# A change to a kernel

A Trainium2 kernel in Tile. Each change is traced through the code before it is run; then its result is given, and at the end why.

## The inputs

From the reference program:

~~~python
D_MODEL = 1024
BATCH = 1
SEQ = 1024
DEPTH = 1
DEC_BATCH = 8
DEC_SEQ = 4
PAST_LEN = 8192
PAGE_SIZE = 128
RET_HEADS = 4
RET_DK = D_MODEL // 8
RET_DV = 2 * RET_DK
RET_QK = RET_HEADS * RET_DK
RET_V = RET_HEADS * RET_DV
RET_CHUNK = 128
ROPE_BASE = 10000.0
SG_GROUPS = 4
SG_GW = D_MODEL // 8
SG_W = SG_GROUPS * SG_GW
SG_CHUNK = 128
X_HEADS = 4
X_DH = D_MODEL // 8
X_W = X_HEADS * X_DH
MEM_LEN = 256
N_BRANCH = 3
D_FF = 2816
CONV_W = 3
EPS = 1e-6
IN_WIDTHS = (RET_QK, RET_QK, RET_V, RET_V, SG_W, SG_W, X_W, N_BRANCH * D_MODEL)
IN_COLS = sum(IN_WIDTHS)
kernel_name = "retention_sgu_memxattn_convffn_step"
F32 = jnp.float32
_first_inputs = setup_inputs
_narrow_inputs = setup_inputs
~~~

The reference program's inputs, by name, type and shape:

~~~text
x_prompt: float32 [1, 1024, 1024]
x_sample: float32 [8, 4, 1024]
mem_prompt: float32 [1, 256, 1024]
state_ret: float32 [1, 8, 4, 128, 256]
state_conv: float32 [1, 8, 2, 5632]
cache_mem_k: float32 [1, 8, 256, 4, 128]
cache_mem_v: float32 [1, 8, 256, 4, 128]
norm_mix_g: float32 [1, 1024]
w_in: float32 [1, 1024, 7680]
b_gate: float32 [1, 3072]
ret_gn_g: float32 [1, 4, 256]
sg_ln_g: float32 [1, 512]
sg_ws: float32 [1, 4, 128, 128]
sg_bs: float32 [1, 4, 128]
mem_norm_g: float32 [1, 1024]
w_mem_kv: float32 [1, 1024, 1024]
w_br_ret: float32 [1, 1024, 1024]
w_br_sg: float32 [1, 512, 1024]
w_br_x: float32 [1, 512, 1024]
w_o: float32 [1, 1024, 1024]
norm_ffn_g: float32 [1, 1024]
w_up: float32 [1, 1024, 5632]
conv_w: float32 [1, 3, 5632]
conv_b: float32 [1, 5632]
w_down: float32 [1, 2816, 1024]
norm_final_g: float32 [1024]
~~~

## The kernel

This version passes the check below. Parts that the changes do not touch are left out, as marked.

~~~python
from collections import deque
from contextlib import ExitStack
import concourse.bass as bass
import concourse.tile as tile
from concourse import mybir
from concourse._compat import with_exitstack
F32 = mybir.dt.float32
F32R = mybir.dt.float32r
AF = mybir.ActivationFunctionType
ALU = mybir.AluOpType
AX = mybir.AxisListType
P = 128
D = 1024
TP = 1024
NSAMP = 32
T = TP + NSAMP
CH = ((0, 384), (384, 384), (768, 288))
H = 4
DK = 128
DV = 256
MEM = 256
NUP = 44
NFF = 22
EPS = 1e-6
NSLOT = 40
# ... lines 26 to 39 stand in the diff
    o += [("gc", 0), ("gc", 1)]
    o += [("bs", j) for j in range(4)]
    for m in range(8):
        if m < 6:
            o += [("gc", m + 2)]
        if m % 2 == 0:
            o += [("bx", m // 2)]
    o += [("ga", m) for m in range(8)]
    o += [("br", m) for m in range(8)]
    o += [("wo", m) for m in range(8)]
# ... lines 50 to 60 left out
SLABS = slab_order()
@with_exitstack
def step_kernel(ctx: ExitStack, tc: tile.TileContext, xT, memT, wslab, cst, ident_d, rope, vec, sgc, sgm, sgs,
                sret, kc, vc, hist, yT, sretp, cstate, ckT, cv, srets, sgv):
    nc = tc.nc
    cp = ctx.enter_context(tc.tile_pool(name="cp", bufs=1))
    wp = ctx.enter_context(tc.tile_pool(name="wp", bufs=1))
    sp = ctx.enter_context(tc.tile_pool(name="sp", bufs=1))
    app = ctx.enter_context(tc.tile_pool(name="app", bufs=2, space=bass.MemoryType.PSUM))
    pctx = ctx.enter_context(ExitStack())
    mpp = pctx.enter_context(tc.tile_pool(name="mpp", bufs=2, space=bass.MemoryType.PSUM))
    dp = ctx.enter_context(tc.tile_pool(name="dp", bufs=1, space=bass.MemoryType.DRAM))
    def slot(name, dt=F32, shape=None):
        return sp.tile(shape or [P, T], dt, tag="S", name=name, bufs=NSLOT)
    def small(name, shape, bufs=2):
        return cp.tile(shape, F32, tag=name, name=name, bufs=bufs)
    def mp():
        return mpp.tile([P, 3, 512], F32, tag="mp", name="mp")
    def ap():
        return app.tile([P, 512], F32, tag="ap", name="ap")
    def dma(out, in_):
        nc.sync.dma_start(out=out, in_=in_)
    def mm(out, l, r, start=True, stop=True):
        nc.tensor.matmul(out=out, lhsT=l, rhs=r, start=start, stop=stop)
    def act(out, in_, func=AF.Identity, scale=1.0, bias=0.0, **kw):
        nc.scalar.activation(out=out, in_=in_, func=func, scale=scale, bias=bias, **kw)
    def vtt(out, a, b, op):
        nc.vector.tensor_tensor(out=out, in0=a, in1=b, op=op)
    def ptt(out, a, b, op):
        nc.gpsimd.tensor_tensor(out=out, in0=a, in1=b, op=op)
    def stt(out, a, s, b, op0, op1):
        nc.vector.scalar_tensor_tensor(out=out, in0=a, scalar=s, in1=b, op0=op0, op1=op1)
    def f(t):
        return t.bitcast(F32)
# ... lines 95 to 98 left out
    raws, hil, wst = {}, {}, {"d": 0, "p": 0, "live": 0}
    def w_dma():
        i = wst["d"]
        if i < len(SLABS) and i - wst["p"] < 2:
            t = wp.tile([P, 1024], F32, tag="wr", name="wr", bufs=2)
            dma(t, wslab[i])
            raws[i] = t
            wst["d"] += 1
    def w_prep():
        i = wst["p"]
# ... lines 109 to 132 stand in the diff
    def step():
        while gens:
            try:
                next(gens[0])
                return True
            except StopIteration:
                gens.popleft()
        return False
    wait = []
    def later(n, fn):
        wait.append([n, fn])
    def hook(w=1.0):
        for e in wait:
            e[0] -= 1
        while wait and wait[0][0] <= 0:
            wait.pop(0)[1]()
        rate[1] += rate[0] * w
        while rate[1] >= 1.0:
            rate[1] -= 1.0
            step()
    def drain():
        while step():
            pass
    def fm(key, ops, kbase=0, free=True, corder=False):
        hi, lo = w_get(key)
        hv = hi.rearrange("p (k c) -> p k c", c=P)
        lv = lo.rearrange("p (k c) -> p k c", c=P)
        ps = mp()
        n = len(ops)
        if corder:
            w_ahead()
            for c, (c0, w) in enumerate(CH):
                for k in range(n):
                    rh, rl = ops[k]
                    for i, (a, r) in enumerate(((hv, rh), (hv, rl), (lv, rh))):
                        mm(ps[:, c, 0:w], a[:, kbase + k, :], r[:, c0:c0 + w],
                           start=(k == 0 and i == 0), stop=(k == n - 1 and i == 2))
                    hook(1.0 / 3)
        else:
            for k in range(n):
                rh, rl = ops[k]
                for i, (a, r) in enumerate(((hv, rh), (hv, rl), (lv, rh))):
                    for c, (c0, w) in enumerate(CH):
                        mm(ps[:, c, 0:w], a[:, kbase + k, :], r[:, c0:c0 + w],
                           start=(k == 0 and i == 0), stop=(k == n - 1 and i == 2))
                if k == 0 or k == 3:
                    w_ahead()
                hook()
        if free:
            w_free(key)
        return ps
    def tm(keys, ops, evac):
        ws = [w_get(k) for k in keys]
        wv = [(a.rearrange("p (k c) -> p k c", c=256), b.rearrange("p (k c) -> p k c", c=256)) for a, b in ws]
        for t in range(9):
            if t % 3 == 0:
                ps = mp()
            M = P if t < 8 else NSAMP
            o = ps[0:M, t % 3, 0:256]
            for k in range(8):
                wh, wl = wv[k // 4]
                ah, al = ops[k]
                sl = slice(t * P, t * P + M)
                mm(o, ah[:, sl], wh[:, k % 4, :], start=(k == 0), stop=False)
                mm(o, ah[:, sl], wl[:, k % 4, :], start=False, stop=False)
                mm(o, al[:, sl], wh[:, k % 4, :], start=False, stop=(k == 7))
                if k == 3 and t < 8:
                    hook()
            if t % 3 == 2:
                for j in range(3):
                    u = t - 2 + j
                    evac(u, ps[0:P if u < 8 else NSAMP, j, 0:256])
            if t == 1:
                w_ahead()
            if t < 8:
# ... lines 208 to 260 stand in the diff
            dma(xr[k], xT[k])
        cosT = slot("cosT")
        sinT = slot("sinT")
        cB = slot("cB")
        dma(ident, ident_d)
# ... lines 266 to 302 stand in the diff
            sw = slot("sw")
            out = slot(name)
            for (a, b) in ((0, 64), (64, 0)):
                for o, i in zip(seg(sw), psv(ps)):
                    nc.scalar.copy(out=o[a:a + 64], in_=i[b:b + 64])
            for o, i, c in zip(seg(out), psv(ps), seg(cosT)):
                vtt(o, i, c, ALU.mult)
            ptt(sw, sw, sinT, ALU.mult)
            vtt(out, out, sw, ALU.add)
            return out
        def silu_evac(ps):
            th = slot("th")
            out = slot("silu")
            scaled(out, ps)
            act(th, out, AF.Tanh, scale=0.5)
            stt(out, th, 1.0, out, ALU.add, ALU.mult)
# ... lines 319 to 327 stand in the diff
            s0 = [slot("s0", shape=[P, 4, DV]) for _ in range(2)]
            for i in range(2):
                dma(s0[i], sret[h, :, 4 * i:4 * i + 4, :])
            qs = qt[:, TP:T]
            ks = kt[:, TP:T]
# ... lines 333 to 338 stand in the diff
                nc.vector.bn_stats(out=bs[0:M], in_=src)
# ... lines 340 to 346 stand in the diff
                rt = slot("rt")
                rts[p] = rt
                for i in range(2):
                    sl = slice((2 * p + i) * P, (2 * p + i + 1) * P)
                    mm(a[:, i * P:(i + 1) * P], kt[:, sl], qt[:, sl])
                for i in range(2):
                    sl = slice((2 * p + i) * P, (2 * p + i + 1) * P)
                    nc.tensor.transpose(a[:, 256 + i * P:256 + (i + 1) * P], kt[:, sl], ident)
                vtt(rt[:, 0:256].rearrange("p (a b) -> p a b", a=2), a[:, 0:256].rearrange("p (a b) -> p a b", a=2),
                    cB[:, CDM + h * P:CDM + (h + 1) * P].unsqueeze(1).to_broadcast([P, 2, P]), ALU.mult)
                act(rt[:, 256:512], a[:, 256:512], scale=cB[:, CKD + h:CKD + h + 1])
            def B(n):
# ... lines 359 to 371 left out
                S[0] = new
                norm_rows(a[:, 256:512], rt[:, 512 + i * DV:512 + (i + 1) * DV], P, cB[:, CEQ + h:CEQ + h + 1])
            def C(p):
                rt = rts.pop(p)
                a = ap()
                for e in range(2):
                    for i in range(2):
                        nc.tensor.transpose(a[:, e * 256 + i * P:e * 256 + (i + 1) * P],
                                            rt[:, 512 + i * DV + e * P:512 + i * DV + (e + 1) * P], ident)
                for e in range(2):
                    stt(ot[e][:, p * 256:(p + 1) * 256], a[:, e * 256:(e + 1) * 256],
                        vecs[:, VGN + 2 * h + e:VGN + 2 * h + e + 1], silu[e][:, p * 256:(p + 1) * 256],
# ... lines 384 to 402 stand in the diff
                    norm_rows(sc[0][0:32, 0:256], st[0:32, 512:768], 32, cB[0:32, CES + h:CES + h + 1])
# ... lines 404 to 410 stand in the diff
                if i % 2:
                    later(2, lambda: dma(srets[h, :, 4 * (i // 2):4 * (i // 2) + 4, :], t))
            def SD():
                a = ap()
                for e in range(2):
                    nc.tensor.transpose(a[:, e * 32:e * 32 + 32], st[0:32, 512 + e * P:512 + (e + 1) * P],
                                        ident[0:32, 0:32])
                for e in range(2):
                    stt(ot[e][:, TP:T], a[:, e * 32:e * 32 + 32],
                        vecs[:, VGN + 2 * h + e:VGN + 2 * h + e + 1], silu[e][:, TP:T], ALU.mult, ALU.mult)
# ... lines 421 to 429 left out
        mops = []
        mss = []
        scr = [dp.tile([P, T], F32, name=f"scr{i}") for i in range(16)]
        scx = [dp.tile([P, T], F32, name=f"scx{i}") for i in range(8)]
        def memprep():
# ... lines 435 to 441 left out
            for i in range(2):
                hi = slot("mh", F32R, [P, 4, MEM])
                lo = slot("ml", F32R, [P, 4, MEM])
                for k in range(4):
                    g = vecs[:, VMN + 4 * i + k:VMN + 4 * i + k + 1]
                    act(hi[:, k, :], mraw[i][:, k, :], scale=g)
                    stt(lo[:, k, :], mraw[i][:, k, :], g, f(hi[:, k, :]), ALU.mult, ALU.subtract)
                    mops.append((hi[:, k, :], lo[:, k, :]))
                    yield
                sq = slot("msq", shape=[P, 4, MEM])
                ptt(sq, mraw[i], mraw[i], ALU.mult)
                yield
                vtt(sq[:, 0:2, :], sq[:, 0:2, :], sq[:, 2:4, :], ALU.add)
                o = s[:, i * MEM:(i + 1) * MEM]
                vtt(o, sq[:, 0, :], sq[:, 1, :], ALU.add)
                if i:
                    vtt(s[:, 0:MEM], s[:, 0:MEM], o, ALU.add)
# ... lines 459 to 543 stand in the diff
        sgS = slot("sgS")
        dma(sgC[:, 0:640], sgc[:, 0:640])
        dma(sgW[:, 0:1024], sgc[:, 640:1664])
        dma(sgS[:, 0:160], sgm)
        dma(sgS[0:32, 256:384], sgs)
        vt = lambda t: vg[t // 2][:, t % 2, :] if t < 8 else sgS[0:32, 512:1024]
        def sg_setup():
            vtt(sgW[:, 0:512].rearrange("p (a b) -> p a b", a=4), sgW[:, 0:512].rearrange("p (a b) -> p a b", a=4),
                sgS[:, 0:128].unsqueeze(1).to_broadcast([P, 4, P]), ALU.mult)
            vtt(sgS[0:32, 256:384].rearrange("p (a b) -> p a b", a=4),
                sgS[0:32, 256:384].rearrange("p (a b) -> p a b", a=4),
                sgS[0:32, 128:160].unsqueeze(1).to_broadcast([32, 4, 32]), ALU.mult)
# ... lines 556 to 558 left out
        def ln_row(t):
            M = P if t < 8 else 32
# ... lines 561 to 596 left out
        def kc_load(h):
            if h < H:
                kcl[h] = [slot("kc", shape=[P, 4, MEM]) for _ in range(2)]
                for i in range(2):
                    dma(kcl[h][i], kc[h, :, 4 * i:4 * i + 4, :])
        def vc_load(h):
            if h < H:
                vcl[h] = [slot("vc", shape=[P, 4, 2, P]) for _ in range(2)]
                for i in range(2):
                    dma(vcl[h][i], vc[h, :, 4 * i:4 * i + 4])
        def xattn(h):
            KT, VM = ktv
            q = xq[h]
            kcs = kcl.pop(h)
            vcs = vcl.pop(h)
            ox = slot("ox")
# ... lines 613 to 619 stand in the diff
                sm = small("xsm", [P, 2])
                rc = small("xrc", [P, 2])
                nc.vector.tensor_reduce(out=mx[0:M, 0:n], in_=src, axis=AX.X, op=ALU.max, negate=True)
                for i in range(n):
                    act(dst[:, i, :], src[:, i, :], AF.Exp, bias=mx[0:M, i:i + 1], accum_out=sm[0:M, i:i + 1])
                nc.vector.reciprocal(out=rc[0:M, 0:n], in_=sm[0:M, 0:n])
                for i in range(n):
                    nc.vector.tensor_scalar(out=dst[:, i, :], in0=dst[:, i, :], scalar1=rc[0:M, i:i + 1],
                                            scalar2=None, op0=ALU.mult)
# ... lines 629 to 686 left out
        def reload(idx, dst):
            raw = {}
# ... lines 689 to 697 left out
        scale = float(DK) ** -0.5
        def sv_unit(fh):
            def sv_evac(t, o):
                act(vt(t)[:, fh * 256:(fh + 1) * 256], o, AF.Gelu_apprx_tanh,
                    scale=rtok[0:P if t < 8 else NSAMP, t:t + 1])
# ... lines 703 to 711 left out
        rate[0] = 1.0
# ... lines 713 to 738 left out
        drain()
        rate[0] = 0.5
# ... lines 741 to 743 left out
        drain()
        rate[0] = 0.0
# ... lines 746 to 751 left out
        rate[0] = 1.0
        for m in range(8):
            if m < 6:
                thc.append(gate(("gc", m + 2), 2, m + 2))
            drain()
# ... lines 757 to 759 left out
        raw = {}
# ... lines 761 to 772 left out
        rate[0] = 1.0
# ... lines 774 to 787 left out
        drain()
        mops = []
# ... lines 790 to 802 left out
        ssq = slot("ssq")
        for m in range(8):
            ps = fm(("wo", m), mops)
            x2 = xres.pop(m)
            for o, i in zip(seg(x2), psv(ps)):
                stt(o, i, 0.5, o, ALU.mult, ALU.add)
            hh, hl = slot("hh", F32R), slot("hl", F32R)
            g = vecs[:, VNF + m:VNF + m + 1]
            act(hh, x2, scale=g)
            stt(hl, x2, g, f(hh), ALU.mult, ALU.subtract)
            h2.append((hh, hl))
            dma(scx[m], x2)
            if m == 0:
                ptt(ssq, x2, x2, ALU.mult)
            else:
                sq = slot("sq")
                ptt(sq, x2, x2, ALU.mult)
# ... lines 820 to 833 stand in the diff
        coll = slot("coll", shape=[P, NUP, 18])
        hsl = slot("hist")
        dma(hsl[:, 0:NUP * 16], hist)
        hv_ = hsl[:, 0:NUP * 16].rearrange("p (m b j) -> p m b j", b=8, j=2)
        x2t = []
        def conv(mt, ps):
            z = slot("z")
            zs = small("zs", [P, 8, 6], 2)
            nc.gpsimd.memset(z[:, 0:2], 0.0)
            nc.gpsimd.tensor_copy(zs[:, :, 0:2], hv_[:, mt])
            vtt(z[:, 2:770].rearrange("p (a b) -> p a b", a=2), ps[:, 0:2, 0:384],
                rst[:, 0:768].rearrange("p (a b) -> p a b", a=2), ALU.mult)
# ... lines 846 to 852 left out
            def steps():
                act(c[:, 0:TP], z[:, 2:1026], scale=w(2), bias=b)
                act(cs, zs[:, :, 2:6], scale=w(2), bias=b)
                nc.gpsimd.tensor_copy(coll[:, mt, 0:2], z[:, 1024:1026])
                nc.gpsimd.tensor_copy(coll[:, mt, 2:18].rearrange("p (b j) -> p b j", b=8), zs[:, :, 4:6])
                yield
                for j in (1, 0):
                    stt(c[:, 0:TP], z[:, j:j + TP], w(j), c[:, 0:TP], ALU.mult, ALU.add)
                    stt(cs, zs[:, :, j:j + 4], w(j), cs, ALU.mult, ALU.add)
                    yield
            return c, steps()
        acts = {}
        def gated_act(j, ca, ga, cb, gb):
# ... lines 866 to 872 stand in the diff
                ps = fm(("up", j), h2)
                if j == 0:
                    early["ps"] = ps
                    ps = fm(("up", NFF), h2)
                    drain()
                    ca, ga = early["a"]
                    cb, gb = conv(NFF, ps)
                    for _ in ga:
                        pass
                    act(ca, ca, AF.Gelu_apprx_tanh)
                    gens.append(gated_act(j, ca, ga, cb, gb))
                    continue
                ca, ga = conv(j, ps)
# ... lines 886 to 891 left out
                drain()
                gens.append(gated_act(j, ca, ga, cb, gb))
        def dn_get(g):
            ws = []
            for j in (2 * g, 2 * g + 1):
                hi, lo = w_get(("dn", j))
                ws.append((hi.rearrange("p (k c) -> p k c", c=P), lo.rearrange("p (k c) -> p k c", c=P)))
            return ws
        def terms(g, ws):
            r = []
            for x in range(2):
                ah, al = acts[2 * g + x]
                r += [(ws[x][0], ah), (ws[x][0], al), (ws[x][1], ah)]
            return r
        def dn_free(g):
            for j in (2 * g, 2 * g + 1):
                w_free(("dn", j))
                del acts[j]
        def down(g):
            ws = dn_get(g)
            tr = terms(g, ws)
            for m in range(8):
                ps = mp()
                for i, (a, r) in enumerate(tr):
                    for c, (c0, w) in enumerate(CH):
                        mm(ps[:, c, 0:w], a[:, m, :], r[:, c0:c0 + w], start=(i == 0), stop=(i == 5))
                for o, i in zip(seg(x2t[m]), psv(ps)):
                    vtt(o, o, i, ALU.add)
                if m == 1:
                    w_ahead()
# ... lines 922 to 973 stand in the diff
    c = np.zeros((P, NC_), np.float32)
    dk = float(DK) ** -0.5
    blk = (np.arange(32)[:, None] // 4 == np.arange(32)[None, :] // 4)
    ti = np.arange(32) % 4
    bm = (np.arange(32)[:, None] // 4 == np.arange(8)[None, :])
    for h in range(H):
        e = np.exp(-(n + 1.0) * lg[h])
        c[:, CDM + h * P:CDM + (h + 1) * P] = np.where(n[None, :] >= n[:, None], e[:, None] * dk, 0.0)
        c[:, CKD + h] = np.exp((127.0 - n) * lg[h]) * dk
# ... lines 983 to 990 stand in the diff
    ang = (pos[None, :] * inv[:, None]).astype(np.float32).astype(np.float64)
    co, si = np.cos(ang), np.sin(ang)
    rope = np.stack([np.concatenate([co, co]), np.concatenate([-si, si])]).astype(np.float32)
    sgm = np.zeros((P, 160), np.float32)
    sgm[:, 0:128] = n[None, :] >= n[:, None]
    sgm[0:32, 128:160] = blk & (ti[None, :] >= ti[:, None])
    return c, rope, sgm
def _layout(np, i):
    a = {k: np.asarray(v) for k, v in i.items()}
    g = lambda k: a[k][0]
    x = np.concatenate([a["x_prompt"][0], a["x_sample"].reshape(NSAMP, D)], 0)
# ... lines 1002 to 1004 left out
    w_in, mkv = g("w_in"), g("w_mem_kv")
    col = {"q": 0, "k": 512, "v": 1024, "g": 2048, "su": 3072, "sv": 3584, "xq": 4096,
           "ga": 4608, "gb": 5632, "gc": 6656}
    S = np.empty((len(SLABS), P, 1024), np.float32)
    def ktile(w, rows, cols):
        return w[rows[0]:rows[1], cols[0]:cols[1]].reshape(-1, P, cols[1] - cols[0]).transpose(1, 0, 2).reshape(P, -1)
    for n, key in enumerate(SLABS):
        t = key[0]
        m = key[1]
        full = (0, 1024)
        c128 = (m * P, m * P + P)
# ... lines 1016 to 1022 stand in the diff
            S[n] = ktile(w_in, full, (col[t] + m * P, col[t] + m * P + P))
        elif t in ("bs", "bx"):
            w = g("w_br_sg") if t == "bs" else g("w_br_x")
            S[n, :, 0:512] = ktile(w, (0, 512), (2 * m * P, 2 * m * P + P))
            S[n, :, 512:1024] = ktile(w, (0, 512), (2 * m * P + P, 2 * m * P + 2 * P))
        elif t == "br":
            S[n] = ktile(g("w_br_ret"), full, c128)
        elif t == "wo":
            S[n] = ktile(g("w_o"), full, c128)
        elif t == "up":
            S[n] = ktile(g("w_up"), full, c128)
# ... lines 1034 to 1042 left out
    ws, bs = g("sg_ws"), g("sg_bs")
# ... lines 1044 to 1082 left out
~~~

## The check

Each version is built for the chip and then run in the instruction-level simulator with its race detector on. The run must end, and the outputs must be finite and agree with the reference within bounds. A version can fail by a data race, a semaphore race, a deadlock, NaN or inf, wrong values, a read of memory that it has not written, or a refusal by the build. The simulator fills memory that was never written with NaN and refuses most reads of bytes that still belong to an earlier tile. Tile gives a tile its slot at its first write; tiles of one tag take their slots in the order in which the code first writes them, while other ready work may be reordered; a deadlock over slots is found when the kernel is built. The race detector takes semaphore waits and drains, with what follows from them, as order. Queue order serves between TensorE's matmuls and transposes, except in the row-tile case below; on another engine it does not order a compute instruction's write after an earlier compute instruction's read, whatever the distance. It also counts as data races, when nothing orders them, two engines on one PSUM bank and 32-partition quadrant, reads included; two matmuls from different row tiles of one tiling mode into one bank and quadrant; and two Pool instructions in which different Q7 cores both read or both write the same 16 partitions, the cores being counted from each operand's start partition. A wait on an engine's compute instruction covers its earlier compute instructions. Most reads of SBUF or PSUM bytes last written under another tensor's name are refused, padding included.

## Change 1, to the kernel above

~~~diff
--- before.py
+++ after.py
@@ -26,14 +26,14 @@
 VNM, VMN, VBG, VGN, VNF, VFN = 0, 8, 16, 40, 48, 56
 VCW, VCB = 64, 64 + 3 * NUP
 NV = VCB + NUP
-CDM, CQM, CDS, CKD, CEQ, CKS, CES = 0, 512, 768, 896, 900, 904, 936
-NC_ = 940
+CDM, CQM, CDS, CKD, CEQ, CKS, CES, CKM = 0, 512, 768, 896, 900, 904, 908, 912
+NC_ = 920
 def slab_order():
     o = []
     for h in range(H):
         o += [("q", h), ("k", h), ("g", 2 * h), ("g", 2 * h + 1), ("v", h, 0), ("v", h, 1)]
-    o += [("km", m) for m in range(4)] + [("vm", j) for j in range(4)]
-    o += [("su", m) for m in range(4)]
+    o += [("su", 0), ("km", 0), ("km", 1), ("su", 1), ("km", 2), ("km", 3)]
+    o += [("su", 2), ("vm", 0, 0), ("vm", 0, 1), ("su", 3), ("vm", 1, 0), ("vm", 1, 1)]
     o += [("sv", 0, 0), ("sv", 0, 1), ("xq", 0), ("sv", 1, 0), ("sv", 1, 1)]
     o += [("xq", m) for m in range(1, 4)]
     o += [("gb", m) for m in range(8)]
@@ -109,24 +109,28 @@
         while wst["d"] <= i:
             w_dma()
         raw = raws.pop(i)
-        hi = wp.tile([P, 1024], F32R, tag="wh", name="wh", bufs=3)
-        lo = wp.tile([P, 1024], F32R, tag="wl", name="wl", bufs=3)
+        if i < len(SLABS) - 1:
+            hi = wp.tile([P, 1024], F32R, tag="wh", name="wh", bufs=3)
+            lo = wp.tile([P, 1024], F32R, tag="wl", name="wl", bufs=3)
+        else:
+            hi, lo = slot("whs", F32R, [P, 1024]), slot("wls", F32R, [P, 1024])
+            wst["live"] -= 1
         nc.scalar.copy(out=hi, in_=raw)
-        (vtt if i % 2 and SLABS[i][0] in ("km", "vm") else ptt)(lo, raw, f(hi), ALU.subtract)
+        (vtt if i < 2 or SLABS[i][0] in ("km", "vm") and i % 2 else ptt)(lo, raw, f(hi), ALU.subtract)
         hil[SLABS[i]] = (hi, lo)
         wst["p"] += 1
         wst["live"] += 1
         w_dma()
     def w_get(key):
         while key not in hil:
-            assert wst["live"] < 3, key
+            assert wst["live"] < 3 or key in SLABS[-1:], key
             w_prep()
         return hil[key]
     def w_free(key):
         del hil[key]
         wst["live"] -= 1
     def w_ahead():
-        if wst["live"] < 3 and wst["p"] < len(SLABS):
+        if wst["live"] < 3 and wst["p"] < len(SLABS) - 1:
             w_prep()
     gens = deque()
     rate = [0.0, 0.0]
@@ -208,53 +212,70 @@
                 hook()
         for k in keys:
             w_free(k)
-    def split(src, name):
+    def split(src, name, sub=ptt):
         hi = slot(name + "h", F32R)
         lo = slot(name + "l", F32R)
         nc.scalar.copy(out=hi, in_=src)
-        ptt(lo, src, f(hi), ALU.subtract)
+        sub(lo, src, f(hi), ALU.subtract)
         return hi, lo
     def tcols(j):
         return (j * P, P) if j < 8 else (TP, NSAMP)
-    def rstd_tok(ssq, js, dst):
-        js = list(js)
+    def rstd_cols(src, w, dst, s3, fine=False):
+        hi, lo = s3[:, 0:w], s3[:, w:2 * w]
+        nc.scalar.copy(out=hi, in_=src)
+        vtt(lo, src, f(hi), ALU.subtract)
+        yield
         a = ap()
-        for j in js:
-            c0, w = tcols(j)
-            mm(a[0:w, j:j + 1], ssq[:, c0:c0 + w], ones)
-        grp = [(P, [j for j in js if j < 8]), (NSAMP, [j for j in js if j == 8])]
-        for w, g in grp:
-            if g:
-                s = slice(g[0], g[-1] + 1)
-                nc.vector.tensor_scalar(out=dst[0:w, s], in0=a[0:w, s], scalar1=1.0 / D, scalar2=EPS,
-                                        op0=ALU.mult, op1=ALU.add)
-                ptt(dst[0:w, s], dst[0:w, s], nhalf[0:w, s], ALU.pow)
-    def rstd_bc(src, js, out=None):
-        a = ap()
-        js = list(js)
-        base = tcols(js[0])[0]
-        end = base
-        for j in js:
-            c0, w = tcols(j)
-            mm(a[:, c0 - base:c0 - base + w], src[0:w, j:j + 1].to_broadcast([w, P]), ident[0:w, 0:w])
-            end = c0 + w
-        if out is None:
-            nc.scalar.copy(out=rst[:, base:end], in_=a[:, 0:end - base])
-        return a
+        mm(a[:, 0:w], ones, hi, stop=False)
+        mm(a[:, 0:w], ones, lo, start=False)
+        t = slot("rn")
+        ms, y2 = t[:, 0:w], t[:, w:2 * w]
+        act(dst, a[:, 0:w], AF.Abs_reciprocal_sqrt, scale=1.0 / D, bias=epst)
+        nc.vector.tensor_scalar(out=ms, in0=a[:, 0:w], scalar1=1.0 / D, scalar2=EPS, op0=ALU.mult, op1=ALU.add)
+        if fine:
+            yield
+        vtt(y2, dst, dst, ALU.mult)
+        vtt(y2, y2, ms, ALU.mult)
+        if fine:
+            yield
+        nc.vector.tensor_scalar(out=y2, in0=y2, scalar1=-0.5, scalar2=1.5, op0=ALU.mult, op1=ALU.add)
+        vtt(dst, dst, y2, ALU.mult)
+        yield
+    def rstd_all(src):
+        hi, lo = slot("rsh", F32R), slot("rsl", F32R)
+        nc.scalar.copy(out=hi, in_=src)
+        vtt(lo, src, f(hi), ALU.subtract)
+        yield
+        yield
+        ms, y2 = slot("rms"), slot("ry2")
+        for c0, w in CH:
+            a = ap()
+            mm(a[:, 0:w], ones, hi[:, c0:c0 + w], stop=False)
+            mm(a[:, 0:w], ones, lo[:, c0:c0 + w], start=False)
+            act(rst[:, c0:c0 + w], a[:, 0:w], AF.Abs_reciprocal_sqrt, scale=1.0 / D, bias=epst)
+            nc.vector.tensor_scalar(out=ms[:, c0:c0 + w], in0=a[:, 0:w], scalar1=1.0 / D, scalar2=EPS,
+                                    op0=ALU.mult, op1=ALU.add)
+            yield
+        vtt(y2, rst, rst, ALU.mult)
+        vtt(y2, y2, ms, ALU.mult)
+        nc.vector.tensor_scalar(out=y2, in0=y2, scalar1=-0.5, scalar2=1.5, op0=ALU.mult, op1=ALU.add)
+        vtt(rst, rst, y2, ALU.mult)
+        yield
     def scaled(t, ps):
         for o, i, r in zip(seg(t), psv(ps), seg(rst)):
             vtt(o, i, r, ALU.mult)
     with tc.manual_schedule():
         vecs = cp.tile([P, NV], F32, name="vecs")
         ident = cp.tile([P, P], F32, name="ident")
-        ones = cp.tile([P, 1], F32, name="ones")
+        ones = cp.tile([P, P], F32R, name="ones")
+        epst = cp.tile([P, 1], F32, name="epst")
         nhalf = cp.tile([P, 9], F32, name="nhalf")
         rst = cp.tile([P, T], F32, name="rst")
         rtok = cp.tile([P, 9], F32, name="rtok")
         xr = [slot("xr") for _ in range(8)]
         dma(vecs, vec)
+        dma(xr[0], xT[0])
         w_dma()
-        dma(xr[0], xT[0])
         dma(xr[1], xT[1])
         w_dma()
         for k in range(2, 8):
@@ -266,37 +287,55 @@
         dma(cosT, rope[0])
         dma(sinT, rope[1])
         dma(cB[:, 0:NC_], cst)
-        nc.vector.memset(ones, 1.0)
         nc.vector.memset(nhalf, -0.5)
+        warm = cp.tile([P, 9], F32, name="warm")
+        act(warm, nhalf)
+        nc.vector.memset(f(ones), 1.0)
+        nc.vector.memset(epst, EPS)
         hops = [(slot("hh", F32R), slot("hl", F32R)) for _ in range(8)]
-        sst = slot("sst")
-        w_prep()
         for k in range(8):
             hh, hl = hops[k]
             g = vecs[:, VNM + k:VNM + k + 1]
             act(hh, xr[k], scale=g)
             stt(hl, xr[k], g, f(hh), ALU.mult, ALU.subtract)
-            sq = slot("sq") if k else sst
-            if k % 2:
-                ptt(sq, xr[k], xr[k], ALU.mult)
-            else:
-                act(sq, xr[k], AF.Square)
-            if k:
-                vtt(sst, sst, sq, ALU.add)
+            if k == 0:
+                w_prep()
+        sst = xr[7]
         nc.vector.tensor_scalar(out=vecs[:, VBG:VBG + 32], in0=vecs[:, VBG:VBG + 32], scalar1=0.5, scalar2=None,
                                 op0=ALU.mult)
         def xnorm():
-            for _ in range(9):
-                yield
-            rstd_tok(sst, range(9), rtok)
-            yield
+            for _ in range(5):
+                yield
+            for k in range(8):
+                act(xr[k], xr[k], AF.Square)
+                for a, b in {2: ((1, 0),), 4: ((3, 2), (3, 1)), 6: ((5, 4), (5, 3)), 7: ((7, 6), (7, 5))}.get(k, ()):
+                    vtt(xr[a], xr[a], xr[b], ALU.add)
+                yield
+            for _ in range(8):
+                yield
+            yield from rstd_all(sst)
             for j in range(3):
-                rstd_bc(rtok, range(3 * j, 3 * j + 3))
-                yield
+                a = ap()
+                for i in range(3):
+                    t = 3 * j + i
+                    c0 = t * P
+                    w = min(P, T - c0)
+                    nc.tensor.transpose(a[0:w, i * P:(i + 1) * P], rst[:, c0:c0 + w], ident)
+                n = 3 if j < 2 else 2
+                nc.vector.tensor_copy(rtok[:, 3 * j:3 * j + n], a[:, 0:384].rearrange("p (a b) -> p a b", b=P)[:, 0:n, 0])
+                if j == 2:
+                    nc.vector.tensor_copy(rtok[0:NSAMP, 8:9], a[0:NSAMP, 256:257])
+                yield
+            early["g"] = silu_evac(early["ps"])
+            yield
+            vtt(early["q"], early["q"], rst, ALU.mult)
+            yield
+            vtt(early["k"], early["k"], rst, ALU.mult)
+            yield
             vtt(cosT, cosT, rst, ALU.mult)
+            yield
             vtt(sinT, sinT, rst, ALU.mult)
             yield
-            early["q"] = rope_evac(early["ps"], "q")
         early = {}
         gens.append(xnorm())
         def rope_evac(ps, name):
@@ -319,9 +358,8 @@
             return out
         gam = [1.0 - 2.0 ** (-5 - h) for h in range(H)]
         outq = []
-        def retention(h, qt, kt, silu, V, st):
+        def retention(h, qt, kt, silu, V, st, s3):
             V8 = lambda n: V[n // 4][:, (n % 4) * 256:(n % 4) * 256 + 256]
-            vs = st[0:NSAMP, 256:512]
             ot = [slot("ort"), slot("ort")]
             rts = {}
             S = [None]
@@ -333,6 +371,7 @@
             qm = st[:, 0:256].rearrange("p (b t) -> p b t", b=8)
             kdm = [None]
             def norm_rows(src, dst, M, eps):
+                nc.scalar.copy(out=dst, in_=src)
                 bs = small("bst", [P, 6])
                 mv = small("mv", [P, 2])
                 rs = small("grs", [P, 1])
@@ -340,7 +379,7 @@
                 nc.vector.bn_aggr(out=mv[0:M], in_=bs[0:M])
                 ptt(rs[0:M], mv[0:M, 1:2], eps, ALU.add)
                 ptt(rs[0:M], rs[0:M], nhalf[0:M, 0:1], ALU.pow)
-                nc.vector.tensor_scalar(out=dst, in0=src, scalar1=mv[0:M, 0:1], scalar2=rs[0:M],
+                nc.vector.tensor_scalar(out=dst, in0=dst, scalar1=mv[0:M, 0:1], scalar2=rs[0:M],
                                         op0=ALU.subtract, op1=ALU.mult)
             def A(p):
                 a = ap()
@@ -384,19 +423,24 @@
                         ALU.mult, ALU.mult)
             def SA():
                 a = ap()
-                mm(a[0:32, 0:32], ks, qs)
-                nc.tensor.transpose(a[0:32, 128:256], ks, ident)
-                kdm[0] = slot("kdm", shape=[P, 8, P])
-                vtt(st[0:32, 768:800], a[0:32, 0:32], cB[0:32, CDS + 32 * h:CDS + 32 * h + 32], ALU.mult)
-                vtt(kdm[0][0:32], a[0:32, 128:256].unsqueeze(1).to_broadcast([32, 8, P]),
-                    cB[0:32, CKS + 8 * h:CKS + 8 * h + 8].unsqueeze(2).to_broadcast([32, 8, P]), ALU.mult)
-                ptt(qm, qs.unsqueeze(1).to_broadcast([P, 8, 32]),
+                ks3 = st[:, 928:1024]
+                nc.vector.tensor_copy(ks3.rearrange("p (a b) -> p a b", a=3), ks.unsqueeze(1).to_broadcast([P, 3, NSAMP]))
+                mm(a[0:96, 0:32], ks3, qs)
+                nc.tensor.transpose(a[0:96, 128:256], ks3, ident)
+                kdm[0] = slot("kdm", F32R, [P, 8, P])
+                vtt(st[0:96, 768:800], a[0:96, 0:32], cB[0:96, CDS + 32 * h:CDS + 32 * h + 32], ALU.mult)
+                act(st[0:96, 800:928], a[0:96, 128:256], scale=cB[0:96, CKS + h:CKS + h + 1])
+                nc.scalar.copy(out=s3[0:96, 256:416], in_=st[0:96, 768:928])
+                vtt(s3[64:96, 256:416], st[64:96, 768:928], f(s3[64:96, 256:416]), ALU.subtract)
+                vtt(kdm[0][0:96], f(s3[0:96, 288:416]).unsqueeze(1).to_broadcast([96, 8, P]),
+                    cB[0:96, CKM:CKM + 8].unsqueeze(2).to_broadcast([96, 8, P]), ALU.mult)
+                vtt(qm, qs.unsqueeze(1).to_broadcast([P, 8, 32]),
                     cB[:, CQM:CQM + 256].rearrange("p (b t) -> p b t", b=8), ALU.mult)
             sc = [None]
             def SC(i):
                 if i == 0:
                     sc[0] = ap()
-                    mm(sc[0][0:32, 0:256], st[0:32, 768:800], vs, stop=False)
+                    mm(sc[0][0:32, 0:256], s3[0:96, 256:288], s3[0:96, 0:256], stop=False)
                 for b in range(4 * i, 4 * i + 4):
                     mm(sc[0][0:32, 0:256], qm[:, b, :], s0[i][:, b % 4, :], start=False, stop=(b == 7))
                 if i == 1:
@@ -404,7 +448,7 @@
             def SB(i):
                 a = ap()
                 for j in range(2):
-                    mm(a[:, j * DV:(j + 1) * DV], kdm[0][0:32, 2 * i + j, :], vs)
+                    mm(a[:, j * DV:(j + 1) * DV], kdm[0][0:96, 2 * i + j, :], s3[0:96, 0:256])
                 t = s0[i // 2]
                 o = t[:, (2 * i) % 4:(2 * i) % 4 + 2, :].rearrange("p a b -> p (a b)")
                 stt(o, o, gam[h] ** 4, a, ALU.mult, ALU.add)
@@ -459,85 +503,105 @@
                 yield
         for h in range(H):
             rate[0] = 25.5 / 32 if h else 1.0
-            ps = fm(("q", h), hops)
+            qt = rope_evac(fm(("q", h), hops), "q")
+            if h == 0:
+                early["q"] = qt
+            kt = rope_evac(fm(("k", h), hops), "k")
+            if h == 0:
+                early["k"] = kt
+            ps = fm(("g", 2 * h), hops)
             if h:
-                qt = rope_evac(ps, "q")
-                kt = rope_evac(fm(("k", h), hops), "k")
+                s0 = silu_evac(ps)
             else:
                 early["ps"] = ps
-                ps = fm(("k", h), hops)
-                drain()
-                qt = early["q"]
-                kt = rope_evac(ps, "k")
-            silu = [silu_evac(fm(("g", 2 * h + e), hops)) for e in range(2)]
+            ps = fm(("g", 2 * h + 1), hops)
+            while h == 0 and "g" not in early:
+                step()
+            silu = [s0 if h else early["g"], silu_evac(ps)]
             drain()
             V = [slot("V") for _ in range(2)]
             st = slot("st")
-            def v_evac(t, o, V=V, st=st):
+            s3 = slot("s3", F32R)
+            def v_evac(t, o, V=V, st=st, s3=s3):
                 if t < 8:
                     act(V[t // 4][:, (t % 4) * 256:(t % 4) * 256 + 256], o, scale=rtok[:, t:t + 1])
                 else:
-                    act(st[0:NSAMP, 256:512], o, scale=rtok[0:NSAMP, 8:9])
+                    r = rtok[0:NSAMP, 8:9]
+                    for b in (0, 32, 64):
+                        act(s3[b:b + 32, 0:256], o, scale=r)
+                    act(st[32:64, 256:512], o, scale=r)
+                    vtt(s3[32:64, 0:256], st[32:64, 256:512], f(s3[32:64, 0:256]), ALU.subtract)
             if h == H - 1:
                 gens.append(memprep())
                 rate[0] = 1.0
             tm((("v", h, 0), ("v", h, 1)), hops, v_evac)
             drain()
-            gens.append(retention(h, qt, kt, silu, V, st))
-        rate[0] = 0.8
+            gens.append(retention(h, qt, kt, silu, V, st, s3))
         kt_m = slot("ktm", shape=[P, 4, MEM])
         v_m = slot("vm", shape=[P, 2, 512])
         mrs = cp.tile([P, 2], F32, name="mrs")
-        rstd_tok(mss[0], range(2), mrs)
         mbc = slot("mbc")
-        ps1 = mp()
-        ps = mp()
-        for m in range(4):
+        def mem_norm():
+            mr3 = slot("mr3", F32R)
+            yield from rstd_cols(mss[0][:, 0:MEM], MEM, mbc[:, 0:MEM], mr3)
+            a = ap()
+            for i in range(2):
+                nc.tensor.transpose(a[:, i * P:(i + 1) * P], mbc[:, i * P:(i + 1) * P], ident)
+            nc.vector.tensor_copy(mrs, a[:, 0:256].rearrange("p (a b) -> p a b", b=P)[:, :, 0])
+            yield
+        def k_unit(m):
             hi, lo = w_get(("km", m))
             hv = hi.rearrange("p (k c) -> p k c", c=P)
             lv = lo.rearrange("p (k c) -> p k c", c=P)
-            o = ps1[:, m, 0:MEM] if m < 3 else ps[:, 2, 0:MEM]
+            ps = mp()
+            o = ps[:, 0, 0:MEM]
             for k in range(8):
                 rh, rl = mops[k]
                 for i, (a, r) in enumerate(((hv, rh), (hv, rl), (lv, rh))):
                     mm(o, a[:, k, :], r, start=(k == 0 and i == 0), stop=(k == 7 and i == 2))
-                if k == 1 or k == 5:
+                if k == 1:
                     w_ahead()
                 if k % 4 == 3:
                     hook()
             w_free(("km", m))
-            if m == 2:
-                nc.scalar.copy(out=mbc[:, 0:MEM], in_=rstd_bc(mrs, range(2), out=mbc)[:, 0:MEM])
-                vtt(kt_m[:, 0:3, :], ps1[:, 0:3, 0:MEM], mbc[:, 0:MEM].unsqueeze(1).to_broadcast([P, 3, MEM]), ALU.mult)
-        for j in range(4):
-            hi, lo = w_get(("vm", j))
-            hv = hi.rearrange("p (k c) -> p k c", c=512)
-            lv = lo.rearrange("p (k c) -> p k c", c=512)
-            for k in range(2):
-                kk = 2 * j + k
-                ah, al = mops[kk]
-                for t in range(2):
-                    ts_ = slice(t * P, (t + 1) * P)
-                    mm(ps[:, t, :], ah[:, ts_], hv[:, k, :], start=(kk == 0), stop=False)
-                    mm(ps[:, t, :], ah[:, ts_], lv[:, k, :], start=False, stop=False)
-                    mm(ps[:, t, :], al[:, ts_], hv[:, k, :], start=False, stop=(kk == 7))
-                w_ahead()
-                hook()
-            w_free(("vm", j))
-        vtt(kt_m[:, 3, :], ps[:, 2, 0:MEM], mbc[:, 0:MEM], ALU.mult)
-        for t in range(2):
-            act(v_m[:, t, :], ps[:, t, :], scale=mrs[:, t:t + 1])
-        dma(ckT, kt_m)
-        dma(cv, v_m)
-        ktv = [kt_m.rearrange("p a b -> p (a b)"), v_m.rearrange("p a b -> p (a b)")]
+            vtt(kt_m[:, m, :], o, mbc[:, 0:MEM], ALU.mult)
+        def v_unit(m):
+            keys = (("vm", m, 0), ("vm", m, 1))
+            wv = [[x.rearrange("p (k c) -> p k c", c=256) for x in w_get(k)] for k in keys]
+            ps = mp()
+            for t in range(2):
+                o = ps[:, t, 0:256]
+                for k in range(8):
+                    wh, wl = wv[k // 4]
+                    ah, al = [x[:, t * P:(t + 1) * P] for x in mops[k]]
+                    mm(o, ah, wh[:, k % 4, :], start=(k == 0), stop=False)
+                    mm(o, ah, wl[:, k % 4, :], start=False, stop=False)
+                    mm(o, al, wh[:, k % 4, :], start=False, stop=(k == 7))
+                    if k % 4 == 3:
+                        hook()
+                if t == 0:
+                    w_ahead()
+            for k in keys:
+                w_free(k)
+            vtt(v_m[:, :, m * 256:(m + 1) * 256], ps[:, 0:2, 0:256], mrs.unsqueeze(2).to_broadcast([P, 2, 256]), ALU.mult)
         su = []
+        rate[0] = 27 / 40
+        gens.appendleft(mem_norm())
         for m in range(4):
             ps = fm(("su", m), hops)
             t = slot("su")
             scaled(t, ps)
             act(t, t, AF.Gelu_apprx_tanh)
             su.append(t)
+            if m < 2:
+                k_unit(2 * m)
+                k_unit(2 * m + 1)
+            else:
+                v_unit(m - 2)
         drain()
+        later(2, lambda: dma(ckT, kt_m))
+        later(2, lambda: dma(cv, v_m))
+        ktv = [kt_m.rearrange("p a b -> p (a b)"), v_m.rearrange("p a b -> p (a b)")]
         vg = [slot("vg", shape=[P, 2, 512]) for _ in range(4)]
         sgC = slot("sgC")
         sgW = slot("sgW")
@@ -613,7 +677,7 @@
             ys = slot("ys")
             qm = ys[:, 0:256].rearrange("p (b t) -> p b t", b=8)
             qmask = cB[:, CQM:CQM + 256].rearrange("p (b t) -> p b t", b=8)
-            ptt(qm, q[:, TP:T].unsqueeze(1).to_broadcast([P, 8, 32]), qmask, ALU.mult)
+            vtt(qm, q[:, TP:T].unsqueeze(1).to_broadcast([P, 8, 32]), qmask, ALU.mult)
             xt = {}
             def soft(src, dst, M, n):
                 mx = small("xmx", [P, 2])
@@ -820,14 +884,9 @@
                 vtt(ssq, ssq, sq, ALU.add)
             xload(m + 2)
         def fnorm():
-            for _ in range(8):
-                yield
-            rstd_tok(ssq, range(9), rtok)
-            yield
-            yield
-            for j in range(3):
-                rstd_bc(rtok, range(3 * j, 3 * j + 3))
-                yield
+            for _ in range(3):
+                yield
+            yield from rstd_all(ssq)
             early["a"] = conv(0, early["ps"])
         gens.append(fnorm())
         rate[0] = 1.0
@@ -866,7 +925,7 @@
             yield from gb
             vtt(ca, ca, cb, ALU.mult)
             yield
-            acts[j] = split(ca, "ac")
+            acts[j] = split(ca, "ac", vtt if j == NFF - 1 else ptt)
             yield
         def up(g):
             for j in (2 * g, 2 * g + 1):
@@ -922,52 +981,88 @@
                 step()
             dn_free(g)
         G = NFF // 2
+        FG = 2
         up(0)
         for m in range(8):
             x2t.append(slot("x2"))
             dma(x2t[m], scx[m])
         for g in range(1, G):
             up(g)
-            down(g - 1)
-        drain()
-        dma(cstate, coll)
-        pctx.close()
-        tp_ = ctx.enter_context(tc.tile_pool(name="tpp", bufs=6, space=bass.MemoryType.PSUM))
+            if g <= G - FG:
+                down(g - 1)
         ssf = slot("ssf")
-        rsy = cp.tile([P, 9], F32, name="rsy")
-        ws = dn_get(G - 1)
-        tr = terms(G - 1, ws)
-        FCH = ((0, 512, range(0, 4)), (512, 256, range(4, 6)), (768, 288, range(6, 9)))
+        rsy = slot("rsy")
+        sy3 = slot("sy3", F32R)
+        FCH = ((0, 512), (512, 288), (800, 256))
         def fin(c):
-            c0, w, js = FCH[c]
-            rstd_tok(ssf, js, rsy)
-            yield
-            a = rstd_bc(rsy, js, out=rsy)
-            for m in range(8):
-                y = slot("y")
-                stt(y[:, 0:w], x2t[m][:, c0:c0 + w], vecs[:, VFN + m:VFN + m + 1], a[:, 0:w], ALU.mult, ALU.mult)
-                dma(yT[m, :, c0:c0 + w], y[:, 0:w])
-                if m % 4 == 3:
-                    yield
-        for c, (c0, w, js) in enumerate(FCH):
-            for m in range(8):
-                ps = tp_.tile([P, 512], F32, tag="tp", name="tp")
-                for i, (a, r) in enumerate(tr):
-                    mm(ps[:, 0:w], a[:, m, :], r[:, c0:c0 + w], start=(i == 0), stop=(i == 5))
-                o = x2t[m][:, c0:c0 + w]
-                vtt(o, o, ps[:, 0:w], ALU.add)
-                if m == 0:
-                    act(ssf[:, c0:c0 + w], o, AF.Square)
+            c0, w = FCH[c]
+            r = rsy[:, c0:c0 + w]
+            if c < 2:
+                yield
+            yield from rstd_cols(ssf[:, c0:c0 + w], w, r, sy3, fine=True)
+            for m in range(0, 8, 2):
+                y = slot("y", shape=[P, 2, 512])
+                for i in range(2):
+                    if i or c < 2:
+                        ptt(y[:, i, 0:w], x2t[m + i][:, c0:c0 + w], r, ALU.mult)
+                    else:
+                        stt(y[:, i, 0:w], x2t[m + i][:, c0:c0 + w], vecs[:, VFN + m + i:VFN + m + i + 1], r,
+                            ALU.mult, ALU.mult)
+                if c == 2:
+                    dma(yT[m:m + 2, :, c0:c0 + w].rearrange("m p t -> p m t"), y[:, :, 0:w])
                 else:
-                    sq = slot("sq")
-                    act(sq[:, 0:w], o, AF.Square)
-                    ptt(ssf[:, c0:c0 + w], ssf[:, c0:c0 + w], sq[:, 0:w], ALU.add)
-                if m >= 2:
-                    step()
+                    later(2, lambda m=m, y=y: dma(yT[m:m + 2, :, c0:c0 + w].rearrange("m p t -> p m t"),
+                                                  y[:, :, 0:w]))
+                yield
+        trs = []
+        def fin_evac(c, us, pss):
+            c0, w = FCH[c]
+            sl = slice(c0, c0 + w)
+            sqs = {}
+            for m in us:
+                vtt(x2t[m][:, sl], x2t[m][:, sl], pss[m], ALU.add)
+            for m in us:
+                sqs[m] = ssf[:, sl] if m == 0 else slot("sq")[:, 0:w]
+                act(sqs[m], x2t[m][:, sl], AF.Square)
+            for m in us:
+                if m:
+                    vtt(ssf[:, sl], ssf[:, sl], sqs[m], ALU.add)
+            for m in us:
+                if c < 2 or m % 2:
+                    act(x2t[m][:, sl], x2t[m][:, sl], scale=vecs[:, VFN + m:VFN + m + 1])
+        rate[0] = 1.0
+        for c, (c0, w) in enumerate(FCH):
+            for ms in ((range(0, 6), (6, 7)) if c == 0 else (range(0, 3), range(3, 6), (6, 7))):
+                pss = {}
+                for m in ms:
+                    if m % 3 == 0:
+                        ps = mp()
+                    pss[m] = ps[:, m % 3, 0:w]
+                if c == 2 and 7 in pss:
+                    pss[7] = ap()[:, 0:w]
+                for x in range(FG):
+                    if c == 0 and m == 5:
+                        while wst["p"] < len(SLABS):
+                            w_prep()
+                        if x == FG - 1:
+                            drain()
+                            act(warm, vecs[:, 0:9], AF.Abs_reciprocal_sqrt)
+                            dma(cstate, coll)
+                        trs.append(terms(G - FG + x, dn_get(G - FG + x)))
+                    for m in ms:
+                        for i, (a, r) in enumerate(trs[x]):
+                            mm(pss[m], a[:, m, :], r[:, c0:c0 + w], start=(x == 0 and i == 0),
+                               stop=(x == FG - 1 and i == 5))
+                        if x == FG - 1:
+                            if m % 3 == 2 or m == 7 or (m == 6 and c == 2):
+                                fin_evac(c, [u for u in ms if m - m % 3 <= u <= m and (c < 2 or m < 7 or u == 7)], pss)
+                            if c:
+                                hook()
             drain()
             gens.append(fin(c))
+        while wait:
+            wait.pop(0)[1]()
         drain()
-        dn_free(G - 1)
 def _consts(np):
     lg = np.log1p(-2.0 ** (-5.0 - np.arange(4))).astype(np.float32).astype(np.float64)
     n = np.arange(P)
@@ -983,8 +1078,11 @@
         c[:, CEQ + h] = EPS * np.exp(-2.0 * (n + 1.0) * lg[h])
         es = np.exp(-(ti + 1.0) * lg[h])
         c[0:32, CDS + 32 * h:CDS + 32 * h + 32] = np.where(blk & (ti[None, :] >= ti[:, None]), es[:, None] * dk, 0.0)
-        c[0:32, CKS + 8 * h:CKS + 8 * h + 8] = bm * (np.exp((3.0 - ti) * lg[h]) * dk)[:, None]
+        c[0:32, CKS + h] = np.exp((3.0 - ti) * lg[h]) * dk
         c[0:32, CES + h] = EPS * np.exp(-2.0 * (ti + 1.0) * lg[h])
+    c[0:32, CKM:CKM + 8] = bm
+    for a, b in ((CDS, CDS + 128), (CKS, NC_)):
+        c[32:64, a:b] = c[64:96, a:b] = c[0:32, a:b]
     c[:, CQM:CQM + 256] = bm.T.reshape(1, 256)
     inv = np.power(np.float32(10000.0), -np.arange(0, DK, 2, dtype=np.float32) / np.float32(DK))
     pos = np.concatenate([np.arange(TP), 8192 + ti]).astype(np.float32)
@@ -1016,7 +1114,7 @@
         if t == "km":
             S[n] = ktile(mkv, full, c128)
         elif t == "vm":
-            S[n] = ktile(mkv, (m * 256, m * 256 + 256), (512, 1024))
+            S[n] = ktile(mkv, (key[2] * 512, key[2] * 512 + 512), (512 + m * 256, 768 + m * 256))
         elif t in ("v", "sv"):
             S[n] = ktile(w_in, (key[2] * 512, key[2] * 512 + 512), (col[t] + m * 256, col[t] + m * 256 + 256))
         elif t in col:
~~~

### Trace

1. The hunks in order.
 - Constants: CKS shrinks to 4 columns, CES = 908, CKM = 912, NC_ = 920. The slab order interleaves su, km and vm; vm keys gain a half index.
 - w_prep: the last slab goes to slots "whs"/"wls" of tag S; w_get and w_ahead are adapted.
 - split gains `sub`. rstd_tok and rstd_bc go; rstd_cols and rstd_all use F32R `ones` [P,P], `epst` and Abs_reciprocal_sqrt.
 - Prologue: `warm`, `epst` and the `f(ones)` memset; the squares, now in xnorm, go in place in xr.
 - xnorm is rewritten with early["g"], ["q"], ["k"].
 - retention: s3 (F32R, three stacked blocks of 32 partitions), and norm_rows copies first.
 - The memory branch becomes mem_norm, k_unit and v_unit. xattn's qm moves to Vector. fnorm is rewritten. The last FG = 2 down groups are deferred, in mp/ap PSUM. _consts and _layout follow.

2. Constants. CKS 904..907, CES 908..911, CKM 912..919 and NC_ 920 do not overlap. `for a, b in ((CDS, CDS + 128), (CKS, NC_))` copies rows 0:32 to 32:64 and 64:96. CDS+128 = 896 = CKD, so CKD and CEQ stay intact. Each `c[0:32, CKM:CKM + 8] = bm` is in place before the copy. CQM runs 512..767. Closed.

3. Slabs. vm (m, half) holds rows half*512..+512 and columns 512+256m..768+256m: four k tiles of 256, 1024 in all. v_unit reads `wv[k // 4]` and `wh[:, k % 4, :]`, which matches. mem_kv has K in 0..511 and V in 512..1023. The order su0, km0, km1, su1, km2, km3, su2, vm00, vm01, su3, vm10, vm11 equals the loop's use: m=0 calls k_unit(0), k_unit(1); m=1 calls k_unit(2), k_unit(3); m=2 v_unit(0); m=3 v_unit(1). In v_unit(0) two slabs are live when `w_ahead` runs, so a third is prepared: live 3. After both frees live is 1. Closed.

4. `ones` as F32R: memset writes through f(ones). The matmul reads `ones` F32R as lhsT against hi F32R, so the dtypes match, as in `mm` of F32R hi and lo. 1.0 is exact in the rounded format. Does a producer rule for F32R reject bytes written as F32? The passing kernel writes F32R tiles as such and only reads through f(). New writes through f() occur for `ones` alone; every other F32R write (hi, lo, s3, kdm) goes to the F32R view. The Trainium skill does not say that a bitcast write is refused. The residual doubt stands.

5. rstd_cols: hi and lo are w columns each of s3, whose width is T = 1056. For w = 512, 2w = 1024; `t` also fits. For mss, w = 256. The PSUM tile is 512 wide and w is at most 512. The first matmul has start true, stop false; the second start False, stop default True. Then Scalar reads the bank and Vector reads the bank: two engines on one bank. The PSUM page in the Trainium skill calls reads against reads a collision; Tile's bank tracker serializes such a pair within a tensor. Closed by that rule. The Newton step is y(1.5 − 0.5·y²·ms), correct. Bias epst is a [P,1] pointer, written by Vector memset before its first use.

6. rstd_all: CH widths 384, 384, 288 cover 1056, so ms and rst are wholly written before `vtt(y2, rst, rst, ...)`. The ones matmul puts the same column sum on every partition, so rst is a broadcast. For rtok, transpose of rst[:, c0:c0+w] gives a[token, p]; column 0 of each 128-block is the token's value. For j = 2, t = 8: w = min(128, 1056−1024) = 32, output a[0:32, 256:384]. Columns 6..7 come from n = 2; `a[:, 0:384]...[:, 0:n, 0]` reads blocks 0 and 1 only, and rtok[0:32, 8:9] reads a[0:32, 256:257]. All written. The first n at j<2 is 3. Transposing F32 with F32 ident is legal.

7. The square tree. At k=2: xr1 += xr0. At k=4: xr3 += xr2, xr3 += xr1. At k=6: xr5 += xr4, xr5 += xr3. At k=7: xr7 += xr6, xr7 += xr5. All eight are included, and sst = xr[7]. Each pair's members are squared: at k=2 xr0 and xr1 are; at 4, xr3 and xr2; at 6, xr5 and xr4. hh/hl of xr are traced in the prologue before the squares, so a Scalar write in place after Vector reads is ordered by Tile. Does anything read xr as the residual later? xload comes from a left-out part; the former code kept xr in slots, and reload uses `xT` or scratch in unseen lines. That these are fresh loads is suggested by `xres.pop(m)` with `xload(m + 2)`, but not printed.

8. Early evacuation, h = 0. rope is linear per token, so q = rope(raw)·rst later is correct: cosT and sinT are raw for q and k, and are multiplied by rst afterwards for h ≥ 1. Does the multiplication of cosT precede the k evacuation of head 0? Generator steps come from hooks. xnorm needs 5 + 8 + 8 = 21 yields, then rstd_all (2 + 3 + 1 = 6), 3 for rtok, then the g step. fm hooks 8 per call at rate 1. q and k and g0 give 24 steps, with rtok at 28..30 and the g step the 31st; so g1 (24 to 32) contains it. Steps 1..5 yield, 6..13 squares, 14..21 idle, 22 first split, 23 idle, 24..26 chunks, 27 Newton, 28..30 transposes, 31 g, 32 q. early["ps"] is set after g0's 24th hook. "q" and "k" were set after 8 and 16. `while h == 0 and "g" not in early: step()` covers any lag. silu_evac for g1 needs rst, written at 27. Could V use mp while early["ps"] is held? mp has 2 bufs: ps(g0) and ps(g1), both free before tm. fm g1 itself takes the second. Fine.

9. PSUM for rope in head 0: q's ps is released before g0. `ap` has 2 banks, mp 6: 8 banks. pctx is no longer closed early; no tpp pool is opened. Closed at exactly 8.

10. s3 product. Blocks: s3[0:32] = vh, [32:64] = v−vh (vl), [64:96] = vh. v_evac writes rounded act to three blocks, st[32:64,256:512] the unrounded v from PSUM partitions 0:32; then vtt in partitions 32:64 for both inputs. Left operands: rows 0:32 and 32:64 rounded kh, rows 64:96 the difference kl. The sum is kh·vh + kh·vl + kl·vh: right. Scalar crossing from partition 0 to 64 also occurs in rope_evac's 64 shift. `act(st[32:64], o, scale=r)` likewise.

11. SA. ks3 = st[:, 928:1024] is 96 columns; st ranges: qm 0:256, v 256:512, norm output 512:768, 768:800 decay, 800:928 k. No overlap. a[0:96,0:32] and a[0:96,128:256] lie in one bank; the transpose clears bits only, data stays. `nc.vector.tensor_copy` of ks broadcast to 3×32 is legal. s3[0:96, 256:416] is 160 columns from st 768:928: decay at 256:288, k at 288:416. The copy starts at partition 0 with 96 partitions. Operands of the Vector subtract all start at 64. kdm F32R [0:96], read by matmul [0:96], written wholly. K = 96 rows from partition 0 for both operands.

12. SC accumulates F32R and F32 matmuls into one group: start at the first, then qm F32. The bank is common and fp32 in PSUM, so bits work. CES rows 0:32 are used. norm_rows copies src to dst, then normalises dst in place; bn_stats reads src. For the sample, dst = st[0:32,512:768] and `st[32:64,256:512]` is distinct. Fine.

13. Memory: mss[0][:, 0:MEM] must be complete when mem_norm runs. `gens.appendleft` puts it ahead of the queue; memprep was queued before the tm of head 3 and `drain()` finished it. k_unit(0) reads mbc after fm su0 gives 8·27/40 = 5.4 steps plus hooks 2·0.675: about 6 in all. mem_norm steps: 1 split, 2 the Newton part through its yield, 3 transposes and mrs. All before. But retention's generator is not interrupted midway: drain ended earlier, then it was appended, unstarted. Closed.

14. Deferred end. SLABS last is ("dn", 21). w_ahead stops one before it. In the last phase dn 18..21 are needed: live counts 3 in wp, and one more is in slots, not counted. After down(G−3 = 8) frees dn 16, 17, trs at x = 0 needs dn 18, 19; the `while wst["p"] < len(SLABS): w_prep()` prepares all. Three wp slots hold 18, 19, 20, and 21 goes to the slot. `if c == 0 and m == 5` on the first ms (range(0,6), last m = 5) holds for x = 0 and 1 with m left by the inner loop at 5; on ms = (6,7) m = 7, so trs is built once. `g <= G - FG` = 9 runs down(8) at g = 9; g = 10 omits it. During up(10) live slabs: dn18.. may wait while up keys are needed; slab order is left out. `w_get` asserts live < 3, a build-time property of unseen order; if dn 18, 19 follow up 21 and 43, it holds.

15. Chunk banks. c = 0: six m in two mp tiles, 6 banks; then (6,7) the third mp tile reuses the first, after its evacuation. fin_evac at m = 2 covers 0..2, at 5 covers 3..5. At c = 2, m = 6 evacuates [6], m = 7 [7] in ap. c < 2: m = 7 covers 6, 7. FCH offsets 0..512..800..1056 cover. Squares precede the in-place gain in program order; fin's ptt uses gained x2t, and for c = 2 only odd m are gained while even use stt with VFN: `if i or c < 2`, matching.

16. fin(1) and fin(2) reuse sy3, and the earlier fin is drained before the next is appended. `later` lambdas bind m, y but take c0, w from the closure of that fin call, constant there. `while wait` flushes. y shape [P,2,512] = 4096 B fits a 4224 B slot. The act read-write of `warm` [P,9] from vecs is legal.

17. Slot life: the new tiles number a few; x2t 8, acts pairs for 4 tiles = 8, h2 16, coll, sq, ssf, rsy, sy3, whs, wls, y: 8+8+16+1+2+3+2 = 40, but h2 is dead after up(10). The wls slot is first written after it. The z and c slots of the last gated act pass before. Slots are taken in first-write order; mbc, kt_m, v_m fit where they did before. No cycle shows.

18. Weighing: the sharpest accesses are the stacked s3 blocks, closed by `act(s3[b:b + 32, 0:256], o, scale=r)`, and the deferred slab, closed by `wst["live"] -= 1`. Residual risks are the slot life and the F32R memset. The forecast is a pass.

Verdict before the run: it passes the check (chance of passing: 71 in 100).

### Result

The version passed the check.

## Why change 1 passed

A near version produced NaN or inf:

~~~text
output 0 (1, 1024, 1024): relative error nan (under 2e-2 is asked for); farthest at (0, 512, 256): nan for 0.6660199761390686; 221184 of 1048576 elements are not finite
output 1 (8, 4, 1024): relative error 3.802e-05 (under 2e-2 is asked for); farthest at (5, 0, 445): -1.2150392532348633 for -1.2155715227127075
output 2 (1, 1, 4, 128, 256): relative error 7.193e-06 (under 2e-2 is asked for); farthest at (0, 0, 3, 2, 52): -1.1666820049285889 for -1.1668727397918701
output 3 (1, 1, 2, 5632): relative error 1.344e-06 (under 2e-2 is asked for); farthest at (0, 0, 1, 5522): -3.345856189727783 for -3.345871925354004
[cut]
~~~

From that version to this one:

~~~diff
--- before.py
+++ after.py
@@ -1061,4 +1061,6 @@
             drain()
             gens.append(fin(c))
+        while wait:
+            wait.pop(0)[1]()
         drain()
 def _consts(np):
~~~

The easiest break is in the stores that `fin` postpones with `later(2, ...)`: only `hook()` counts them down, and `drain()` only calls `step()`. While c = 2 runs, `if c: hook()` fires 8 times. `fin(1)` spends five steps before its first pair: one for `if c < 2`, four in `rstd_cols` with `fine=True`. The pair m = 0 is queued in hook 6, m = 2 in hook 7 and m = 4 in hook 8. A hook counts before it steps, so only m = 0 is stored, in hook 8. The following `drain()` queues m = 6, and no hook comes after it.

`while wait: wait.pop(0)[1]()` issues those three stores. `fin(0)` stores its m = 0 pair in hook 8 of c = 1 and its other three pairs in the hooks of c = 2, and `fin(2)` stores directly.

The near version lacks exactly these two lines. Its message gives 221184 non-finite elements: 6 tiles × 128 features × 288 columns = 221184. The position it names, (0, 512, 256), is the first token of the chunk `(512, 288)` and the first feature of m = 2. The rule comes from the code and the checker: output bytes never written stay NaN. A chip would leave those rows unwritten too (not run).

The trace in hindsight. The forecast was right. Step 16 met the deciding line with "`while wait` flushes", but counted neither the 8 hooks of c = 2 nor the three stores left over, so the real risk was named and not worked out.

Step 17 is false in "The z and c slots of the last gated act pass before": `w_prep` runs at x = 0, while the `drain()` that runs that generator comes at x = FG-1 = 1, and no hook lies between.

Steps 7, 14 and 17 rested on left-out lines: the residual reload, the end of the slab order and slot life. The pass settles these for the build and the simulator, as it does the doubt over `f(ones)` in step 4.

To carry over. When stores are postponed by a counter that only hooks advance, count the hooks left after the last store is queued, and check that a flush issues the remainder, since draining the generators does not.
